# A change to a kernel

A Trainium2 kernel in raw Bass. Each change is traced through the code before it is run; then its result is given, and at the end why.

## The inputs

From the reference program:

~~~python
D_MODEL = 1024
BATCH = 1
SEQ = 256
DEPTH = 1
HEAD_DIM = 64
RMS_EPS = 1e-6
NEG_INF = -1e30
ATTN_SCALE = HEAD_DIM ** -0.5
POOL_WIDTH = 512
POOL_GROUPS = 4
POOL_GROUP_DIM = POOL_WIDTH // POOL_GROUPS
POOL_WINDOWS = (2, 4, 8, 16)
SWA_Q_HEADS = 8
SWA_KV_HEADS = 2
SWA_GROUP = SWA_Q_HEADS // SWA_KV_HEADS
SWA_WINDOW = 128
SWA_BLOCK = 128
SWA_WIDTH = SWA_Q_HEADS * HEAD_DIM
SWA_KV_WIDTH = SWA_KV_HEADS * HEAD_DIM
MOBA_HEADS = 8
MOBA_BLOCK = 256
MOBA_TOPK = 3
MOBA_Q_CHUNK = 64
MOBA_WIDTH = MOBA_HEADS * HEAD_DIM
N_BRANCH = 3
IN_SIZES = (POOL_WIDTH, POOL_WIDTH,
            SWA_WIDTH, SWA_KV_WIDTH, SWA_KV_WIDTH, SWA_WIDTH,
            MOBA_WIDTH, MOBA_WIDTH, MOBA_WIDTH, MOBA_WIDTH,
            N_BRANCH * D_MODEL)
IN_WIDTH = sum(IN_SIZES)
N_FOX_HEADS = 8
N_SB_HEADS = 8
FOX_WIDTH = N_FOX_HEADS * HEAD_DIM
SB_WIDTH = N_SB_HEADS * HEAD_DIM
N_GROUPS = 4
EXPERTS_PER_GROUP = 4
N_EXPERTS = N_GROUPS * EXPERTS_PER_GROUP
TOP_K_EXPERTS = 2
N_MOD = 6
def setup_inputs(seed=0):
    out = dict(first_inputs(seed))
    for name, value in second_inputs(seed + 1).items():
        if name != "x":
            out[name + "_2"] = value
    return out
def setup_inputs(seed=0):
    import zlib
    import numpy as np
    out = dict(_drawn_inputs(seed))
    spreads = {}
    factors = {'sink_logits': 8.0,
     'ada_b_2': 3.33,
     'norm1_g_2': 8.0,
     'b_forget_2': 8.0,
     'norm2_g_2': 5.529,
     'router_group_b_2': 8.0,
     'router_expert_b_2': 8.0,
     'final_g_2': 2.802}
    for name, (base, spread) in spreads.items():
        noise = np.random.default_rng([zlib.crc32(name.encode()), seed]).standard_normal(out[name].shape)
        drawn = base * np.exp(spread * noise) if base else spread * noise
        out[name] = jnp.asarray(drawn.astype(out[name].dtype))
    for name, factor in factors.items():
        out[name] = (out[name] * factor).astype(out[name].dtype)
    return out
~~~

## The kernel

This version passes the check below. Parts that the changes do not touch are left out, as marked.

~~~python
from contextlib import ExitStack
import numpy as np
import concourse.bass as bass
from concourse import mybir
F32 = mybir.dt.float32
F32R = mybir.dt.float32r
I32 = mybir.dt.int32
ALU = mybir.AluOpType
ACT = mybir.ActivationFunctionType
X = mybir.AxisListType.X
LN_EXP, SILU_SET = "natural_log_exp_and_others", "silu_and_others"
P = 128
T = 256
TT = T // P
D = 1024
KD = D // P
HD = 64
W512 = 512
EPS = 1e-6
# ... lines 20 to 41 left out
VEC = {}
# ... lines 43 to 72 left out
def plan():
# ... lines 74 to 251 left out
    steps.append(("scale", 3, 1))
# ... lines 253 to 264 left out
    places, before = [], {}
# ... lines 266 to 312 left out
STEPS, CHUNKS = plan()
UNITS = [s[1:] for s in STEPS if s[0] == "unit"]
# ... lines 315 to 336 left out
SPLITS = [s[1] for s in STEPS if s[0] == "split" and s[2] == pieces(s[1])[0] and s[1] != ROAMING]
HIGHS = [s[1:] for s in STEPS if s[0] == "split"]
DVE_LOWS = [s[1:] for s in STEPS if s[0] == "split_low"]
POOL_LOWS = [h for h in HIGHS if not low_on_dve(*h)]
Y_SPLITS = [s[1] for s in STEPS if s[0] == "y_split"]
# ... lines 342 to 348 stand in the diff
    x_in = a["x"][0]
    def chunk_source(c):
        if c == ("bkv",):
            return a["w_bkv"].rearrange("p (k n) -> p k n", k=KD)
        return a["chunks"][WIDE_CHUNKS.index(c)].rearrange("p (k n) -> p k n", n=D if c[0] == "proj" else W512)
    with ExitStack() as ctx:
        def sb(name, shape, dt=F32):
            return ctx.enter_context(nc.sbuf_tensor(name, shape, dt))
        def sem(name):
            return ctx.enter_context(nc.semaphore(name))
# ... lines 359 to 364 left out
        shared = dict(hT=[P, KD, T], work=[P, 6656], mixed=[P, 3, 4, T],
                      gates=[P, 24, T], fa_w=[P, KD, 8], fa_hi=[P, KD, 8], x_res=[P, TT, D],
                      sig=[P, 2, W512], fox_pick=[104, 8])
        ring = [two_names(f"ring{i}", [P, CHUNK]) for i in range(RING + 2)]
        hT, work, mixed, gates, fa_w, fa_hi, x_res, sig, fox_pick = (two_names(n, shape) for n, shape in shared.items())
        as_rounded = lambda ap: bass.AP(rounded[ap.tensor.name], ap.offset, ap.ap)
        was_rounded = lambda ap: as_rounded(ap).bitcast(F32)
        con = sb("con", [P, N_CON])
        vec = sb("vec", [P, N_VEC])
        gate_rows = sb("gate_rows", [P, 2, D])
        ada_acc = sb("ada_acc", [P, W512])
        attn = sb("attn", [P, 4, 384])
# ... lines 377 to 382 stand in the diff
        c_wide = sb("c_wide", [P, KD, 32])
        c_tmp = sb("c_tmp", [P, 2, KD])
        pw = sb("pw", [P, 4, P])
        pick = sb("pick", [P, 20])
        rbias = sb("rbias", [P, 20])
# ... lines 388 to 395 left out
        fin_g = sig[:, :, :].rearrange("p h n -> p (h n)")
        fox = sig[0:8, :, :].rearrange("p h n -> p (h n)").rearrange("p (r t) -> p r t", r=4)
        fox_split = sig[0:104, :, :].rearrange("p h n -> p (h n)")[:, 0:384]
        tmp = attn[:, :, :].rearrange("p b n -> p (b n)")[:, D:D + W512]
        logit_parts = [tmp[:, t * P:(t + 1) * P] for t in range(TT)]
        junk = attn[:, :, :].rearrange("p b n -> p (b n)")[:, 0:D]
# ... lines 402 to 420 left out
        y_high_pair = x_res[:, 1, :]
# ... lines 422 to 424 left out
        psum = ctx.enter_context(nc.psum_tensor("psum", [P, 8, W512], F32))
        bank = [psum[:, i, :] for i in range(8)]
        unit_bank, o_bank, score_bank, trans_bank = bank[0:3], bank[3], bank[4:6], bank[6:8]
        out_bank = bank[0:4]
        gu_bank, x_bank = bank[4:6], bank[6:8]
        norm_rows = psum[:, 4:6, :].rearrange("p h n -> p (h n)")
        n_late = UNITS.index(("wout", 2, 1, 0))
        def unit_bank_of(n):
            return unit_bank[n % 3] if n < n_late else bank[4 + (n - n_late) % 4]
# ... lines 434 to 441 left out
        fin1_loaded = sem("fin1_loaded")
        fin2_loaded = sem("fin2_loaded")
# ... lines 444 to 469 left out
        x1_ready = sem("x1_ready")
# ... lines 471 to 507 left out
        slotT_ready = sem("slotT_ready")
        y_high_ready = sem("y_high_ready")
        down_done = sem("down_done")
        gated_ready = sem("gated_ready")
# ... lines 512 to 520 stand in the diff
            return (act_evicted if evictor(u) == "act" else dve_evicted), evict_count(u)
        def sigmoids(first_tile, block):
            return [n for n, g in enumerate(SIGMOIDS) if g[1] == first_tile][block - 1 if first_tile < 16 else 0] + 1
        def wait_chunk(eng, c):
            n = CHUNKS.index(c)
# ... lines 526 to 529 left out
        def piece_of(c, q):
            n = CHUNK // (2 if c == ("bkv",) else 1) // SPLIT
            return slice(q * n, (q + 1) * n)
# ... lines 533 to 545 left out
        odd_places = ([ring[RING + 1][:, :]], [flat(gates[:, 8:24, :])],
                      [flat(hT[:, :, :]), mixed[:, 0:2].rearrange("p b k t -> p (b k t)")],
                      [flat(mixed[:, 2]), con[:, CON["mask_causal"].start:CON["mask_causal"].start + 2 * W512],
                       junk, ada_acc[:, :], pw[:, :, :].rearrange("p g n -> p (g n)")])
        def pair_parts(j, odd):
            places = odd_places[j] if odd and j < DOUBLED else [ring[slot_of(j)][:, :]]
            return [c.rearrange("p (k n) -> p k n", n=W512 if j < 4 else D) for c in places]
# ... lines 553 to 568 left out
        def _(sp):
            for t in range(TT):
                sp.dma_start(x_res[:, t, :], x_in[t * P:(t + 1) * P, :]).then_inc(x_loaded[t], 16)
            def load_small():
                sp.dma_start(con[:, P:N_CON], a["con"][:, P:N_CON]).then_inc(con_loaded, 16)
                with nc.allow_non_contiguous_dma(reason="few bytes"):
                    sp.dma_start(pw[:, :, :], a["pool_w"][0].rearrange("g c d -> c g d")).then_inc(small_loaded, 16)
                    sp.dma_start(fa_w[:, :, :].rearrange("p k n -> p (k n)"), a["fa_w"]).then_inc(small_loaded, 16)
                    sp.dma_start(rt_w[:, :, :].rearrange("p k n -> p (k n)"), a["router_w"]).then_inc(small_loaded, 16)
                sp.dma_start(gate_rows[:, :, :], a["gate_b"]).then_inc(gate_rows_loaded, 16)
            assert CHUNKS[0] == FIRST
            first = slot(FIRST).rearrange("p (k n) -> p k n", n=W512)
            for q in pieces(FIRST):
                rows = slice(q * KD // SPLIT, (q + 1) * KD // SPLIT)
                sp.dma_start(first[:, rows, :], chunk_source(FIRST)[:, rows, :]).then_inc(first_loaded[q], 16)
            for n, c in enumerate(CHUNKS):
# ... lines 585 to 589 left out
                if last_use:
                    sp.wait_ge(unit_done, last_use)
                src = chunk_source(c)
                dst = slot(c)[:, 0:src.shape[1] * src.shape[2]]
                sp.dma_start(dst.rearrange("p (k n) -> p k n", n=src.shape[2]), src)\
                  .then_inc(chunk_loaded[at], 16)
            def load(it, pair, odd, j, first=False):
                name, e = PAIR_LOADS[j]
                if first and not odd and j < RING:
                    sp.wait_ge(unit_done, SLOTS_LEFT[j][0])
                elif first and not odd:
                    assert slot_of(j) == RING + (SPLITS.index(("wout", 2, 0)) + 1) % 2
                    sp.wait_ge(unit_done, UNITS.index(("wout", 2, 1, 0)) + 1)
                elif first and j == 3:
                    sp.wait_ge(xn_ready, len(XN_NORMS))
                elif first:
                    sp.wait_ge(unit_done, UNITS.index(("wout", 2, 1, 1)) + 1)
                elif j < DOUBLED:
                    sp.wait_ge(gu_done, it * 2 - 3 + j // 2)
                else:
                    sp.wait_ge(down_done, it * 2 - 1 + j - DOUBLED)
                w = a[name][bass.ds(pair * 2 + e, 1)].rearrange("e p (k n) -> p (e k) n", n=W512 if j < 4 else D)
                at = 0
                for i, part in enumerate(pair_parts(j, odd)):
                    n = part.shape[1]
                    if first and odd and j == 2 and i == 0:
                        sp.wait_ge(unit_done, UNITS.index(("logit", 1)) + 1)
                    if first and odd and j == 3 and i == 3:
                        sp.wait_ge(unit_done, UNITS.index(("mod", 2 * N_MOD - 1)) + 1)
                    if not (first and odd and j == 3 and i in EARLY_PARTS):
                        sp.dma_start(part, w[:, at:at + n]).then_inc(pair_sem(j, odd), 16)
                    at += n
            EARLY_PARTS = (1, 4)
            def load_early(parts):
# ... lines 624 to 626 left out
                for i in parts:
                    at = sum(place.shape[1] for place in places[:i])
                    sp.dma_start(places[i], w[:, at:at + places[i].shape[1]]).then_inc(pair_sem(3, 1), 16)
# ... lines 630 to 633 left out
            def load_rest_of_round(r):
# ... lines 635 to 640 left out
                with sp.Fori(1, PAIRS // 2 - 1) as two_pairs:
# ... lines 642 to 645 left out
            sp.wait_ge(unit_done, UNITS.index(("mix", 1)) + 1)
            load_early(EARLY_PARTS[1:])
            load(0, 0, 0, 1, True)
            sp.wait_ge(scores_masked, 32)
# ... lines 650 to 653 left out
            sp.wait_ge(rounds_ready, 1)
            rounds = sp.value_load(n_rounds[0:1, 0:1], min_val=1, max_val=T // SLOTS)
            with sp.If(rounds > 1):
                with sp.Fori(1, rounds) as r:
                    load_some(r * PAIRS, 0, 0, gates_0 + gates_1 + downs)
# ... lines 659 to 668 stand in the diff
            def product(out, a, b, start, stop):
                nc.tensor.matmul(out, a[0], b[0], start=start, stop=False, skip_group_check=True)
                nc.tensor.matmul(out, a[0], b[1], start=False, stop=False, skip_group_check=True)
                return nc.tensor.matmul(out, a[1], b[0], start=False, stop=stop, skip_group_check=True)
            def x_parts(k, at, n):
# ... lines 674 to 687 left out
            def unit(n, u, halves):
# ... lines 689 to 696 left out
                if kind == "hT":
                    _, norm, t, half = u
                    pe.wait_ge(xn_ready, XN_NORMS.index(((0, 2)[norm], t)) + 1)
# ... lines 700 to 930 left out
            def scatter(odd, t, half):
                cols = slice(half * W512, (half + 1) * W512)
                for y in (y_high_pair, y_pair):
                    last = nc.tensor.matmul(out_bank[2 * t + half], as_rounded(slotT[odd][:, t * P:(t + 1) * P]),
                                            as_rounded(y[:, cols]), start=False, stop=True, skip_group_check=True)
                return last
# ... lines 937 to 962 left out
            def expert_pair(it, before, odd):
# ... lines 964 to 983 left out
                for t in range(TT):
                    for half in range(2):
                        last = scatter(1 - odd, t, half)
# ... lines 987 to 1004 left out
                    last.then_inc(down_done, 1)
            with pe.Fori(0, rounds) as r:
                with pe.Fori(0, PAIRS // 2) as two_pairs:
                    for odd in range(2):
# ... lines 1009 to 1018 stand in the diff
            def link(ins):
                links[0] += 1
                ins.then_inc(act_chain, 1)
                act_e.wait_ge(act_chain, links[0])
# ... lines 1023 to 1026 left out
            nc.scalar.preload_act_table_set(LN_EXP)
            act_e.wait_ge(vec_loaded, 16)
            nc.scalar.activation(c_tmp[:, 0, :], vec[:, VEC["c"]], ACT.Exp, scale=-1.0).then_inc(c_exp, 1)
            def norm_half(n, t):
                if t == 0:
                    nc.scalar.preload_act_table_set(LN_EXP)
                act_e.wait_ge(*evicted(("wout", 1 if n == 1 else 2, t, 0)))
                nc.scalar.activation(junk[:, 0:W512], x_res[:, t, 0:W512], ACT.Square,
# ... lines 1035 to 1052 stand in the diff
                nc.scalar.activation(junk[:, 0:x.shape[1]], x, ACT.Square, accum_out=s[:, 0:1]).then_inc(sumsq_ready, 1)
                act_e.wait_ge(sumsq_ready, i + 1)
                if (n, t) in HALF_NORMS:
                    act_e.wait_ge(half_mean_ready, HALF_NORMS.index((n, t)) + 1)
                link(nc.scalar.activation(s[:, 2:3], s[:, 0:1], ACT.Ln, scale=1.0 / D, bias=eps))
                nc.scalar.activation(s[:, 3:4], s[:, 2:3], ACT.Exp, scale=-0.5).then_inc(guess_ready, 1)
            def unit(n, u):
                b = unit_bank_of(n)
                kind = u[0]
                if evictor(u) == "dve":
# ... lines 1063 to 1068 left out
                    if u in HI_UNITS:
# ... lines 1070 to 1073 left out
                        for k in range(4):
                            f, src = 4 * half + k, b[:, k * P:(k + 1) * P]
                            if kind == "mT" or u[1] == 0:
                                if k == 0:
                                    dst = merged_hi if kind == "mT" else hT
                                    last = nc.scalar.activation(as_rounded(dst[:, f:f + 4, t * P:(t + 1) * P]),
                                                                b.rearrange("p (k t) -> p k t", k=4), ACT.Copy)
                            else:
                                last = nc.scalar.activation(as_rounded(hT[:, f, t * P:(t + 1) * P]), src, ACT.Identity,
                                                            scale=aff[:, 0, f:f + 1], bias=mod[:, f // 4, f % 4:f % 4 + 1])
# ... lines 1084 to 1086 left out
                if kind == "fm":
                    dst = dict(cq=qm, ck=km, bq=qs, ax=pool_x, qa=qm, ka=km, qb=qs, kb=kb2)[u[1]]
                    scale = HD ** -0.5 if u[1] in ("cq", "bq", "qa", "qb") else 1.0
                    last = nc.scalar.activation(dst[:, 2 * u[2]:2 * u[2] + 2, :].rearrange("p n t -> p (n t)"), b,
                                                ACT.Copy, scale=scale)
                elif kind == "tm":
# ... lines 1093 to 1097 left out
                    last = nc.scalar.activation(dst, b, ACT.Copy)
                elif kind == "ada":
                    if u[1] >= 1:
                        act_e.wait_ge(unit_done, UNITS.index(("mod", u[1] - 1)) + 1)
                    last = nc.scalar.activation(ada_acc[:, :], b, ACT.Copy)
                elif kind == "bkv":
                    last = nc.scalar.activation(kvs, b[:, :], ACT.Copy)
                elif kind == "fa":
                    last = nc.scalar.activation(fox[:, 0, :], b[0:8, 0:T], ACT.Identity,
                                                bias=vec[0:8, VEC["b_forget"]])
                elif kind == "xT":
                    last = nc.scalar.activation(hT[:, 0:4, u[1] * P:(u[1] + 1) * P], b.rearrange("p (k t) -> p k t", k=4), ACT.Copy)
                elif kind == "FT":
                    last = nc.scalar.activation(foxT[:, :, :].rearrange("p t h -> p (t h)"), b[:, 0:16], ACT.Copy)
                last.then_inc(act_evicted, 1)
            def probs(h):
                s = score[:, h % 2, :]
                if h < 24:
                    st = hstat[:, h % 2, :]
                    act_e.wait_ge(max_ready, h + 1)
                    if 8 <= h < 16:
                        nc.scalar.activation(st[:, 4:6], st[:, 0:2], ACT.Exp, bias=vec[:, VEC["sink"]][:, h - 8:h - 7])
                    nc.scalar.activation(s[:, 0:P], s[:, 0:P], ACT.Exp, bias=st[:, 0:1], accum_out=st[:, 2:3])
                    nc.scalar.activation(s[:, P:384], s[:, P:384], ACT.Exp, bias=st[:, 1:2], accum_out=st[:, 3:4])\
                      .then_inc(exp_done, 1)
                else:
# ... lines 1124 to 1130 left out
                    link(nc.scalar.activation(z, z, ACT.Exp, scale=-1.0))
                    nc.scalar.activation(z, z, ACT.Ln, bias=1.0).then_inc(exp_done, 1)
            def turned(h):
# ... lines 1134 to 1136 left out
                if h < 24:
                    nc.scalar.activation(probT[:, h % 2, :], trans_bank[h % 2][:, 0:384], ACT.Copy)\
                      .then_inc(pt_evicted, 1)
                else:
                    act_e.wait_ge(stick_ready, h - 23)
                    nc.scalar.activation(probT[:, h % 2, :], score[:, h % 2, :], ACT.Exp).then_inc(pt_evicted, 1)
            def sigmoid(first_tile):
# ... lines 1144 to 1149 left out
                if block == 2:
                    nc.scalar.preload_act_table_set(LN_EXP)
            gates_made = [0]
            def split(c, q):
# ... lines 1154 to 1165 left out
                nc.scalar.activation(as_rounded(high_piece(c, q)), src[:, piece_of(c, q)], ACT.Copy).then_inc(chunk_hi, 1)
            def y_split(br):
# ... lines 1168 to 1170 left out
                nc.scalar.activation(as_rounded(y_high[br]), y_low[br], ACT.Copy).then_inc(y_hi, 1)
            def load_final_g(i):
                if i == 0:
                    act_e.wait_ge(*evicted(SILU_UNITS[-1]))
                    act_e.dma_start(fin_g, a["fin1"]).then_inc(fin1_loaded, 16)
                else:
                    act_e.wait_ge(scores_done, 12)
                    act_e.wait_ge(scores_masked, 24)
                    act_e.dma_start(fin_g, a["fin2"]).then_inc(fin2_loaded, 16)
            def xn_scaled(n, t):
                act_e.wait_ge(rstd_ready, t + 1)
                nc.scalar.activation(xn[:, t, :], x_res[:, t, :], ACT.Identity,
                                     scale=stat[:, NORMS.index((n, t)), 7:8]).then_inc(xn_ready, 1)
            def fa_split():
                act_e.wait_ge(small_loaded, 16 * 3)
                nc.scalar.activation(as_rounded(fa_hi[:, :, :]), fa_w[:, :, :], ACT.Copy).then_inc(fa_hi_ready, 1)
            def logf():
                act_e.wait_ge(act_evicted, evict_count(("fa",)))
                link(nc.scalar.activation(fox[:, 1, :], fox[:, 0, :], ACT.Abs))
                link(nc.scalar.activation(fox[:, 2, :], fox[:, 1, :], ACT.Exp, scale=-1.0))
                nc.scalar.activation(fox[:, 1, :], fox[:, 2, :], ACT.Ln, bias=1.0).then_inc(fox_log, 1)
            n = 0
            for s in STEPS:
# ... lines 1194 to 1196 left out
                elif s[0] == "norm":
                    norm(s[1], s[2])
# ... lines 1199 to 1210 left out
                elif s[0] == "route":
                    act_e.wait_ge(group_shifted, 1)
                    nc.scalar.activation(rt[:, 100:140], rt[:, 100:140], ACT.Exp).then_inc(group_exp, 1)
            def xg_half(it):
                act_e.wait_ge(gather_done, it * 2 + 1)
                for k in range(4):
                    last = nc.scalar.activation(xg[:, k, :], x_bank[0][:, k * P:(k + 1) * P], ACT.Identity,
                                                scale=aff[:, 1, k:k + 1],
                                                bias=mod[:, 6:8, :].rearrange("p c j -> p (c j)")[:, k:k + 1])
                last.then_inc(xg_act, 1)
            xg_half(0)
            nc.scalar.preload_act_table_set(SILU_SET)
            act_e.wait_ge(rounds_ready, 1)
            rounds = act_e.value_load(n_rounds[0:1, 0:1], min_val=1, max_val=T // SLOTS)
            with act_e.Fori(0, rounds) as r:
                with act_e.Fori(0, PAIRS) as pair:
# ... lines 1227 to 1231 left out
                    nc.scalar.activation(actT.rearrange("p k s -> p (k s)"), gu_bank[1], ACT.Copy)\
# ... lines 1233 to 1235 left out
                    for half in range(2):
                        cols = slice(half * W512, (half + 1) * W512)
                        if half == 0:
                            act_e.wait_ge(gated_ready, it * 2 + 3)
                            act_e.wait_ge(gated_left, it + 1)
# ... lines 1241 to 1248 stand in the diff
                if s[0] == "split" and not low_on_dve(*s[1:]):
                    _, c, q = s
                    pool_e.wait_ge(chunk_hi, HIGHS.index((c, q)) + 1)
                    w, piece = slot(c), piece_of(c, q)
                    nc.gpsimd.tensor_tensor(as_rounded(w[:, piece]), w[:, piece], was_rounded(high_piece(c, q)), ALU.subtract)\
                      .then_inc(chunk_split_pool, 1)
        @block.vector
        def _(dve):
            v = nc.vector
            links = [0]
            def link(ins):
                links[0] += 1
                ins.then_inc(dve_chain, 1)
                dve.wait_ge(dve_chain, links[0])
            v.memset(one_row, 1.0).then_inc(one_row_ready, 1)
            dve.wait_ge(c_exp, 1)
            link(v.tensor_scalar(c_tmp[:, 1, :], c_tmp[:, 0, :], 1.0, None, ALU.add))
            link(v.reciprocal(c_tmp[:, 0, :], c_tmp[:, 1, :]))
            link(v.memset(c_wide[:, :, :], 0.0))
            v.tensor_tensor(c_wide[:, :, 0], c_tmp[:, 0, :], vec[:, VEC["c"]], ALU.mult).then_inc(c_ready, 1)
            def picks():
                dve.wait_ge(ident_loaded, 16)
                picked = hstat[0:104, 0, 0:8]
                link(v.tensor_reduce(picked, ident[0:104, :].rearrange("p (b j) -> p j b", b=4)[:, 0:8, :], X, ALU.add))
                v.tensor_scalar(as_rounded(fox_pick[:, :]), picked, -1.0, None, ALU.mult)
                v.tensor_reduce(pick[:, :], ident.rearrange("p (b j) -> p j b", b=4)[:, 0:20, :], X, ALU.add)
            def norm_half(n, t):
                s = stat[:, NORMS.index((n, t)), :]
                dve.wait_ge(half_sumsq_ready, HALF_NORMS.index((n, t)) + 1)
                v.tensor_scalar(s[:, 8:9], s[:, 6:7], 1.0 / D, EPS, ALU.mult, ALU.add).then_inc(half_mean_ready, 1)
            def norm(n, t):
                if n not in (0, 3):
                    scale(n, t)
            def scale(n, t):
                i = NORMS.index((n, t))
                s = stat[:, i, :]
                dve.wait_ge(sumsq_ready, i + 1)
                eps = EPS
# ... lines 1287 to 1289 left out
                v.tensor_scalar(s[:, 1:2], s[:, 0:1], 1.0 / D, eps, ALU.mult, ALU.add).then_inc(ms_ready, 1)
# ... lines 1291 to 1293 left out
                link(v.tensor_scalar(s[:, 4:5], y, y, s[:, 1:2], ALU.mult, ALU.mult))
                link(v.tensor_scalar(s[:, 5:6], s[:, 4:5], -0.5, 1.5, ALU.mult, ALU.add))
                last = v.tensor_tensor(s[:, 7:8], y, s[:, 5:6], ALU.mult)
                if n == 3:
                    last.then_inc(rstd_ready, 1)
# ... lines 1299 to 1311 stand in the diff
                        v.scalar_tensor_tensor(xn[:, t, :], x_res[:, t, :], rstd, norm_rows, ALU.mult, ALU.mult)\
                         .then_inc(xn_ready, 1)
                        return
                    if n == 2:
                        dve.wait_ge(x1_ready, 2 * t + 2)
                    v.tensor_scalar(xn[:, t, :], x_res[:, t, :], rstd, None, ALU.mult).then_inc(xn_ready, 1)
            def unit(n, u):
# ... lines 1319 to 1323 left out
                if kind == "fm":
# ... lines 1325 to 1327 left out
                    v.tensor_tensor(flat(z), b, sig[:, i % 2, :], ALU.mult).then_inc(dve_evicted, 1)
# ... lines 1329 to 1332 left out
                if kind == "hT" and u[1] == 0:
                    _, _, t, half = u
                    rows, cols = slice(4 * half, 4 * half + 4), slice(t * P, (t + 1) * P)
                    last = v.tensor_tensor(as_rounded(hT_lo[:, rows, cols]), b.rearrange("p (k t) -> p k t", k=4),
                                           was_rounded(hT[:, rows, cols]), ALU.subtract)
                elif kind == "hT":
# ... lines 1339 to 1341 left out
                    for k in range(4):
                        f = 4 * half + k
                        last = v.tensor_scalar(hT_lo[:, f, t * P:(t + 1) * P], b[:, k * P:(k + 1) * P], aff[:, 0, f:f + 1],
                                               mod[:, f // 4, f % 4:f % 4 + 1], ALU.mult, ALU.add)
                    link(last)
                    rows = slice(4 * half, 4 * half + 4), slice(t * P, (t + 1) * P)
# ... lines 1348 to 1355 left out
                elif kind == "mix":
                    dve.wait_ge(*evicted(("fm", "az", 1)))
                    for j in range(2):
                        g = 2 * u[1] + j
                        y = mixed[:, 2, g, :]
                        last = v.scalar_tensor_tensor(y, b[:, j * T:(j + 1) * T], vec[:, VEC["pool_scale"]][:, g:g + 1],
                                                      y, ALU.mult, ALU.mult)
                elif kind == "mod":
                    c = u[1]
                    if c // 2 in (2, 5):
                        dve.wait_ge(gate_rows_loaded, 16)
                        row = gate_rows[:, c // 2 == 5, (c % 2) * W512:(c % 2 + 1) * W512]
                        last = v.tensor_tensor(row, b[:, :], row, ALU.add)
                    else:
                        bias = vec[:, VEC["ada_b"]][:, 4 * c:4 * c + 4]
                        last = v.tensor_tensor(mod[:, c, :], b[:, 0:4], bias, ALU.add)
                elif kind == "proj":
# ... lines 1373 to 1376 left out
                    last = v.tensor_tensor(at(br), b, at(br), ALU.mult)
                    if br not in "cf":
                        link(last)
                        dst, one, two = dict(b="bbc", a="aab", s="ffs")[br]
                        last = v.tensor_tensor(at(dst), at(one), at(two), ALU.add)
                elif kind == "wout":
                    _, blk, t, half = u
                    x = x_res[:, t, half * W512:(half + 1) * W512]
                    if blk == 1:
                        last = v.tensor_tensor(x, b[:, :], x, ALU.add)
                    else:
                        dve.wait_ge(dve_evicted, evict_count(u) - 1)
                        link(v.tensor_tensor(tmp, b[:, :], gate_rows[:, 0, half * W512:(half + 1) * W512], ALU.mult))
                        last = v.tensor_tensor(x, x, tmp, ALU.add)
                elif kind == "xT":
                    last = v.tensor_copy(hT[:, 4:8, u[1] * P:(u[1] + 1) * P], b.rearrange("p (k t) -> p k t", k=4))
                elif kind == "rbias":
                    last = v.tensor_tensor(rbias[:, :], b[:, 0:20], vec[:, VEC["router_b"]], ALU.add)
# ... lines 1395 to 1397 left out
                elif kind == "pick":
# ... lines 1399 to 1401 left out
                    rstd = stat[:, NORMS.index((3, t)), 7:8]
# ... lines 1403 to 1442 left out
            def mods(i):
# ... lines 1444 to 1446 left out
                v.scalar_tensor_tensor(aff[:, i, :], mod[:, c:c + 2, :].rearrange("p c j -> p (c j)"), 1.0, g,
                                       ALU.add, ALU.mult).then_inc(mods_ready, 1)
            def masked(h):
# ... lines 1450 to 1461 left out
                else:
                    v.tensor_tensor(s, b[:, 0:384], mask, ALU.add).then_inc(scores_masked, 1)
            def probs(p):
# ... lines 1465 to 1481 left out
                for h in pair:
                    s, st = score[:, h % 2, :], hstat[:, h % 2, :]
                    dve.wait_ge(exp_done, h + 1)
                    if h < 24:
# ... lines 1486 to 1489 left out
                        v.tensor_scalar(s[:, P:384], s[:, P:384], st[:, 7:8], None, ALU.mult).then_inc(probs_ready, 1)
                    else:
                        z = soft[:, h % 2, :]
                        v.scalar_tensor_tensor(z, s, 0.0, z, ALU.max, ALU.add).then_inc(probs_ready, 1)
# ... lines 1494 to 1499 left out
            def outputs(p):
# ... lines 1501 to 1503 left out
                if p < 8:
                    if p in (0, 4):
                        dve.wait_ge(*evicted(("fm", "cz" if p == 0 else "bz", 1)))
                    v.tensor_tensor(y, o_bank[:, 0:T], y, ALU.mult).then_inc(o_evicted, 1)
# ... lines 1508 to 1545 left out
            def route():
# ... lines 1547 to 1563 left out
                v.tensor_tensor(sel, two, top.unsqueeze(2).to_broadcast([P, 8, 4]), ALU.mult).then_inc(sel_ready, 1)
# ... lines 1565 to 1567 left out
                link(v.tensor_tensor(ed, ed, two, ALU.mult))
                link(v.tensor_reduce(esum, ed, X, ALU.add))
                v.reciprocal(gsum, gsum)
                link(v.reciprocal(f, esum))
                link(v.tensor_tensor(f, f, top, ALU.mult))
                link(v.tensor_tensor(f.rearrange("p (t g) -> p t g", t=TT), f.rearrange("p (t g) -> p t g", t=TT),
                                     gsum.unsqueeze(2).to_broadcast([P, TT, 4]), ALU.mult))
                comb = rt[:, 1000:1036].rearrange("p (t e) -> p t e", t=TT)
                for t in range(TT):
                    last = v.tensor_tensor(comb[:, t, 0:16].rearrange("p (g e) -> p g e", e=4), ed[:, 4 * t:4 * t + 4, :],
                                           f[:, 4 * t:4 * t + 4].unsqueeze(2).to_broadcast([P, 4, 4]), ALU.mult)
                link(last)
                link(v.tensor_copy(comb[:, :, 16:18], comb[:, :, 0:2]))
            def slots():
# ... lines 1582 to 1587 left out
                link(v.tensor_reduce(r[:, 3:4], r[:, 0:3], X, ALU.add))
                v.tensor_scalar(n_rounds[:, :], r[:, 3:4], 1.0, None, ALU.add).then_inc(rounds_ready, 1)
# ... lines 1590 to 1595 left out
            for s in STEPS:
# ... lines 1597 to 1599 left out
                elif s[0] not in ("begin", "residual", "xn", "S", "split", "y_split", "sigmoid", "load_final_g"):
                    dict(norm_half=norm_half, split_low=split_low, y_split_low=y_split_low, fa_split=fa_split, norm=norm, P=probs, T=turned, V=outputs, pool=pool, mods=mods, logf=logf,
                         zero=zero, scale_router=scale_router, picks=picks, scale=scale, route=route, slots=slots)[s[0]](*s[1:])
            def xg_half(it):
                dve.wait_ge(gather_done, it * 2 + 2)
                for k in range(4, KD):
                    last = v.tensor_scalar(xg[:, k, :], x_bank[1][:, (k - 4) * P:(k - 3) * P], aff[:, 1, k:k + 1],
                                           mod[:, 7, k - 4:k - 3], ALU.mult, ALU.add)
# ... lines 1608 to 1610 left out
            def combined(it, pair, first=False):
# ... lines 1612 to 1614 left out
                v.tensor_tensor(combine, onehot, columns(comb, pair), ALU.mult).then_inc(combine_ready, 1)
            def slots_turned(it, odd):
                dve.wait_ge(combT_done, it + 1)
                turned = x_bank[0][:, 0:T]
                for e in range(2):
                    v.tensor_reduce(weight[HD:P, e:e + 1], turned[e * SLOTS:(e + 1) * SLOTS, :], X, ALU.add)
# ... lines 1621 to 1630 left out
            def expert_pair(it, pair, odd):
# ... lines 1632 to 1635 left out
                for e in range(2):
                    dve.wait_ge(silu_done, it * 2 + e + 1)
                    v.scalar_tensor_tensor(act[e * SLOTS:(e + 1) * SLOTS, :], sil[HD:P, e, :], weight[HD:P, e:e + 1],
                                           gu_bank[e][HD:P, :], ALU.mult, ALU.mult).then_inc(act_ready, 1)
# ... lines 1640 to 1642 left out
                for e in range(2):
                    dve.wait_ge(down_done, it * 2 + e + 1)
                    rows = slice(e * SLOTS, (e + 1) * SLOTS)
                    left = v.tensor_tensor(y_pair[rows, 0:W512], gu_bank[e][0:HD, :], gate_rows[0:HD, 1, 0:W512], ALU.mult)
                    if e == 1:
                        left.then_inc(gated_left, 1)
                    v.tensor_tensor(y_pair[rows, W512:D], gu_bank[e][HD:P, :], gate_rows[HD:P, 1, W512:D], ALU.mult)\
                     .then_inc(gated_ready, 1)
                for half in range(2):
                    cols = slice(half * W512, (half + 1) * W512)
                    dve.wait_ge(y_high_ready, it * 2 + half + 3)
                    v.tensor_tensor(as_rounded(y_pair[:, cols]), y_pair[:, cols], was_rounded(y_high_pair[:, cols]), ALU.subtract)\
                     .then_inc(y_ready, 1)
            with dve.Fori(0, rounds) as r:
                with dve.Fori(0, PAIRS // 2) as two_pairs:
                    for odd in range(2):
                        expert_pair(r * PAIRS + two_pairs * 2 + odd, two_pairs * 2 + odd, odd)
# ... lines 1660 to 1667 stand in the diff
    if c[0] == "ada":
        w, at = inp["ada_w_2"], c[1] * W512
    elif c == ("proj", "b"):
        return inp["w_proj_b"][0].reshape(2, 4, HD, D).transpose(1, 0, 2, 3).reshape(W512, D)
    elif c[0] == "proj":
# ... lines 1673 to 1677 left out
    elif c[0] in ("bq", "bz"):
        w = inp["w_in"][0][:, IN1[c[0]]:IN1[c[0]] + W512]
        return w.reshape(D, 2, 4, HD).transpose(0, 2, 1, 3).reshape(D, W512)
    elif c[0] in IN1 or c[0] in IN2:
# ... lines 1682 to 1686 left out
def kernel(**inputs):
# ... lines 1688 to 1695 left out
    vec = np.concatenate([np.full((P, 1), EPS, np.float32), columns(inp["norm_g"]), columns(inp["norm1_g_2"]), columns(inp["norm2_g_2"]),
                          columns(inp["c_2"]), columns(inp["pool_scale"]), columns(inp["ada_b_2"]), forget,
                          rows(inp["sink_logits"].reshape(2, 4).T), rows(router_b)], 1)
    ada_b = inp["ada_b_2"].reshape(N_MOD, D)
# ... lines 1700 to 1706 left out
    arrays["norm_row"] = np.ascontiguousarray(inp["norm_g"].reshape(1, D))
# ... lines 1708 to 1715 left out
    out = nc.dram_tensor("out", (1, T, D), F32, kind="ExternalOutput").ap()
# ... lines 1717 to 1719 left out
~~~

## The check

Each version is built for the chip and then run in the instruction-level simulator with its race detector on. The run must end, and the outputs must be finite and agree with the reference within bounds. A version can fail by a data race, a semaphore race, a deadlock, NaN or inf, wrong values, a read of memory that it has not written, or a refusal by the build. The simulator fills memory that was never written with NaN and refuses most reads of bytes that still belong to an earlier tile.

## Change 1, to the kernel above

~~~diff
--- before.py
+++ after.py
@@ -342,7 +342,7 @@
 HI_UNITS = [u for u in UNITS if u[0] in ("mT", "hT")]
 SILU_UNITS = [u for u in UNITS if u[0] == "fm" and u[1] in SILU]
 SIGMOIDS = [s for s in STEPS if s[0] == "sigmoid"]
-NORMS = [s[1:] for s in STEPS if s[0] == "norm"] + [(4, 0), (4, 1)]
+NORMS = [s[1:] for s in STEPS if s[0] == "norm"]
 HALF_NORMS = [s[1:] for s in STEPS if s[0] == "norm_half"]
 XN_NORMS = [s for s in NORMS if s[0] in (0, 2, 3)]
 def two_block_kernel(nc, a, out):
@@ -377,6 +377,7 @@
         score = attn[:, 0:2, :]
         probT = attn[:, 2:4, :]
         stat = sb("stat", [P, 10, 9])
+        last_stat = stat[:, 8:10, :]
         hstat = sb("hstat", [P, 2, 12])
         mod = sb("mod", [P, 2 * N_MOD, 4])
         aff = sb("aff", [P, 2, KD])
@@ -512,9 +513,16 @@
         gated_left = sem("gated_left")
         y_ready = sem("y_ready")
         scatter_done = sem("scatter_done")
-        tile_done = sem("tile_done")
+        part_done = sem("part_done")
+        part_squared = sem("part_squared")
+        half_mean_done = sem("half_mean_done")
+        mean_done = sem("mean_done")
+        guess_done = sem("guess_done")
+        rstd_done = sem("rstd_done")
+        weighted = sem("weighted")
         residuals_done = sem("residuals_done")
-        out_ready = sem("out_ready")
+        left_ready = sem("left_ready")
+        right_ready = sem("right_ready")
         stored = sem("stored")
         block = ctx.enter_context(nc.Block())
         def evicted(u):
@@ -659,10 +667,8 @@
                     load_some(r * PAIRS + 1, 1, 1, gates_0 + gates_1)
                     load_rest_of_round(r)
             for t in range(TT):
-                for half in range(2):
-                    cols = slice(half * W512, (half + 1) * W512)
-                    sp.wait_ge(out_ready, 2 * t + half + 1)
-                    sp.dma_start(out[0][t * P:(t + 1) * P, cols], x_res[:, t, cols]).then_inc(stored, 16)
+                sp.wait_ge(left_ready, t + 1)
+                sp.dma_start(out[0][t * P:(t + 1) * P, 0:W512], x_res[:, t, 0:W512]).then_inc(stored, 16)
             sp.wait_ge(stored, 16 * 2 * TT)
         @block.tensor
         def _(pe):
@@ -1009,10 +1015,10 @@
                         expert_pair(r * PAIRS + two_pairs * 2 + odd, r * (PAIRS // 2) + two_pairs, odd)
             pe.wait_ge(y_ready, rounds * (2 * PAIRS) + 1)
             for t in range(TT):
-                scatter(1, t, 0)
+                scatter(1, t, 0).then_inc(part_done, 1)
             pe.wait_ge(y_ready, rounds * (2 * PAIRS) + 2)
             for t in range(TT):
-                scatter(1, t, 1).then_inc(tile_done, 1)
+                scatter(1, t, 1).then_inc(part_done, 1)
         @block.scalar
         def _(act_e):
             links = [0]
@@ -1035,18 +1041,14 @@
                                      accum_out=stat[:, NORMS.index((n, t)), 6:7]).then_inc(half_sumsq_ready, 1)
             def norm(n, t):
                 i = NORMS.index((n, t))
-                if (n, t) == (4, 0):
-                    nc.scalar.preload_act_table_set(LN_EXP)
                 if n == 0:
                     act_e.wait_ge(x_loaded[t], 16)
                 elif n in (1, 3):
                     act_e.wait_ge(*evicted(("wout", 1 if n == 1 else 2, t, 1)))
-                elif n == 2:
+                else:
                     act_e.wait_ge(x1_ready, 2 * t + 2)
-                else:
-                    act_e.wait_ge(tile_done, t + 1)
                 s = stat[:, i, :]
-                x = x_res[:, t, :] if n < 4 else psum[:, 2 * t:2 * t + 2, :].rearrange("p h n -> p (h n)")
+                x = x_res[:, t, :]
                 eps = vec[:, VEC["eps"]]
                 if (n, t) in HALF_NORMS:
                     x, eps = x[:, W512:D], s[:, 8:9]
@@ -1241,8 +1243,25 @@
                         else:
                             act_e.wait_ge(gated_ready, it * 2 + 4)
                         nc.scalar.activation(as_rounded(y_high_pair[:, cols]), y_pair[:, cols], ACT.Copy).then_inc(y_high_ready, 1)
+            nc.scalar.preload_act_table_set(LN_EXP)
+            for half in range(2):
+                for t in range(TT):
+                    act_e.wait_ge(part_done, 2 * half + t + 1)
+                    nc.scalar.activation(junk[:, 0:W512], bank[2 * t + half], ACT.Square,
+                                         accum_out=last_stat[:, t, half:half + 1]).then_inc(part_squared, 1)
             for t in range(TT):
-                norm(4, t)
+                row = last_stat[:, t, :]
+                act_e.wait_ge(part_squared, TT + t + 1)
+                act_e.wait_ge(half_mean_done, t + 1)
+                link(nc.scalar.activation(row[:, 3:4], row[:, 1:2], ACT.Ln, scale=1.0 / D, bias=row[:, 2:3]))
+                nc.scalar.activation(row[:, 4:5], row[:, 3:4], ACT.Exp, scale=-0.5).then_inc(guess_done, 1)
+            for t in range(TT):
+                act_e.wait_ge(rstd_done, t + 1)
+                act_e.wait_ge(weighted, TT + t + 1)
+                right = x_res[:, t, W512:D]
+                nc.scalar.activation(right, right, ACT.Copy, scale=last_stat[:, t, 8:9]).then_inc(right_ready, 1)
+                act_e.wait_ge(right_ready, t + 1)
+                act_e.dma_start(out[0][t * P:(t + 1) * P, W512:D], right).then_inc(stored, 16)
         @block.gpsimd
         def _(pool_e):
             for s in STEPS:
@@ -1299,13 +1318,12 @@
                     return
                 link(last)
                 rstd = s[:, 7:8]
-                if n in (1, 4):
-                    dve.wait_ge(fin1_loaded if n == 1 else fin2_loaded, 16)
-                    x = x_res[:, t, :] if n == 1 else psum[:, 2 * t:2 * t + 2, :].rearrange("p h n -> p (h n)")
+                if n == 1:
+                    dve.wait_ge(fin1_loaded, 16)
                     for half in range(2):
                         cols = slice(half * W512, (half + 1) * W512)
-                        v.scalar_tensor_tensor(x_res[:, t, cols], x[:, cols], rstd, fin_g[:, cols], ALU.mult, ALU.mult)\
-                         .then_inc(x1_ready if n == 1 else out_ready, 1)
+                        v.scalar_tensor_tensor(x_res[:, t, cols], x_res[:, t, cols], rstd, fin_g[:, cols], ALU.mult, ALU.mult)\
+                         .then_inc(x1_ready, 1)
                 else:
                     if n == 0:
                         dve.wait_ge(norm_rows_ready, 1)
@@ -1660,8 +1678,34 @@
                 dve.wait_ge(onehot_ready, r * PAIRS + PAIRS + 1)
                 v.tensor_scalar(pos, pos, -float(SLOTS), None, ALU.add).then_inc(pos_moved, 1)
                 dve.wait_ge(pos_moved, r + 1)
+            def weigh_part(t, half):
+                dve.wait_ge(part_done, 2 * half + t + 1)
+                cols = slice(half * W512, (half + 1) * W512)
+                v.tensor_tensor(x_res[:, t, cols], bank[2 * t + half], fin_g[:, cols], ALU.mult).then_inc(weighted, 1)
+            dve.wait_ge(fin2_loaded, 16)
             for t in range(TT):
-                norm(4, t)
+                weigh_part(t, 0)
+            for t in range(TT):
+                row = last_stat[:, t, :]
+                dve.wait_ge(part_squared, t + 1)
+                v.tensor_scalar(row[:, 2:3], row[:, 0:1], 1.0 / D, EPS, ALU.mult, ALU.add).then_inc(half_mean_done, 1)
+            for t in range(TT):
+                weigh_part(t, 1)
+            for t in range(TT):
+                row = last_stat[:, t, :]
+                y = row[:, 4:5]
+                dve.wait_ge(half_mean_done, t + 1)
+                dve.wait_ge(part_squared, TT + t + 1)
+                v.tensor_scalar(row[:, 5:6], row[:, 1:2], 1.0 / D, row[:, 2:3], ALU.mult, ALU.add).then_inc(mean_done, 1)
+                dve.wait_ge(guess_done, t + 1)
+                dve.wait_ge(mean_done, t + 1)
+                link(v.tensor_scalar(row[:, 6:7], y, y, row[:, 5:6], ALU.mult, ALU.mult))
+                link(v.tensor_scalar(row[:, 7:8], row[:, 6:7], -0.5, 1.5, ALU.mult, ALU.add))
+                v.tensor_tensor(row[:, 8:9], y, row[:, 7:8], ALU.mult).then_inc(rstd_done, 1)
+                dve.wait_ge(rstd_done, t + 1)
+                left = x_res[:, t, 0:W512]
+                dve.wait_ge(weighted, t + 1)
+                v.tensor_scalar(left, left, row[:, 8:9], None, ALU.mult).then_inc(left_ready, 1)
 def by_partition(w):
     return np.ascontiguousarray(w.reshape(-1, P, w.shape[1]).transpose(1, 0, 2).reshape(P, -1))
 def chunk_weights(inp, c):
~~~

### Trace

1. The hunks in order.
 - `NORMS` loses (4,0) and (4,1).
 - `last_stat = stat[:, 8:10, :]` is new.
 - Semaphores: two go (`tile_done`, `out_ready`) and nine come.
 - SP stores only left halves, on `left_ready`.
 - PE increments `part_done` after every final `scatter`.
 - ACT `norm` loses its n==4 arms.
 - ACT tail: four squares, each of one bank, into `junk[:, 0:W512]`, then Ln/Exp per t, then right-half scaling and stores.
 - DVE `scale` loses n==4.
 - DVE tail: `weigh_part`, half mean, Newton step, left-half scaling.

2. Statistics rows. Do `last_stat` rows 8 and 9 overlap a live norm? `stat` is `[P, 10, 9]`. The old list placed (4,0),(4,1) last, and the old final rows fit the ten-row tensor, so eight remain at rows 0 to 7. Columns used are 0..8, inside 9. Each is written before it is read: 0 and 1 by the squares, 2 by the half mean, 3 and 4 by ACT, 5 to 8 by DVE.

3. `part_done` counts. PE runs (t0,h0)=1, (t1,h0)=2, (t0,h1)=3, (t1,h1)=4. Both readers wait `2 * half + t + 1`, giving 1,2,3,4 for the same pairs. `scatter` writes `out_bank[2 * t + half]`, which is `bank[2 * t + half]`: banks 0, 2, 1, 3. PE completes matmuls in program order by the Trainium skill (TensorE), and each increment sits on the second matmul, so the count means that bank's sum is done.

4. Overwriting `x_res` while PE reads. `y_high_pair = x_res[:, 1, :]`. `weigh_part(1, 0)` writes its left half at `part_done` 2, when both left scatters have finished; `weigh_part(1, 1)` writes the right at 4. That holds. Does `weigh_part(0, 0)`, released at 1, hit `y_pair`, still read by scatter(1,1,0)? The definition of `y_pair` is left out. The removed code wrote all of `x_res[:, 0, :]` after `tile_done` 1, while scatter(1,1,1) could still read `y_pair[:, 512:]`; it passed, so `y_pair` is evidently not there.

5. `junk` as a weight place. `odd_places[3]` contains `junk`, holding down weights of odd pairs. The first square follows `part_done` 1, which on PE follows every down matmul. The old tail wrote the same area at an equivalent point.

6. Arithmetic. Column 2 is left/D + EPS. Ln takes right·(1/D) plus that bias; Exp with -0.5 gives the guess. Column 5 is the same mean on DVE, and columns 6 to 8 form y·(1.5 − 0.5·y²·m). Left and right halves are both (sum·fin_g)·rstd. The values match the removed formula.

7. Waits on the small operands. `part_squared` runs 1,2 for left and 3,4 for right; ACT waits 3,4 before Ln, DVE waits 1,2 for the half mean and 3,4 for column 5. `half_mean_done` 1,2 guards column 2 on both engines. `guess_done` guards column 4 and `mean_done` column 5. Columns 6 and 7 pass through `link`, and `rstd_done` covers 8 on both engines.

8. Stores. `weighted` runs (0,0)=1,(1,0)=2,(0,1)=3,(1,1)=4. ACT waits 3,4 for right halves and DVE 1,2 for left. ACT waits `right_ready` before its DMA; SP waits `left_ready`. Four DMAs add 64 to `stored`, and only the full total `16 * 2 * TT` is waited on, so sharing the semaphore is harmless.

9. Cycle? DVE increments every `y_ready` before its tail, so PE finishes all four scatters. ACT squares need only PE; the half means need squares; Ln needs those; Newton needs Exp; right scaling needs Newton. No edge turns back.

10. Operand legality. `weigh_part` has one PSUM input and one SBUF input on VectorE, which is allowed. `ACT.Copy` takes a `[P,1]` scale; ACTIVATE accepts pointer scale operands, and nothing printed forbids it with Copy. The semaphore total is left out.

11. Same-bank reads. At `part_done` 1, ACT issues `nc.scalar.activation(junk[:, 0:W512], bank[2 * t + half], ACT.Square` on bank 0, all 128 partitions. At the same count DVE issues `v.tensor_tensor(x_res[:, t, cols], bank[2 * t + half], fin_g[:, cols], ALU.mult)` on bank 0. What separates them? ACT's wait names only `part_done`; DVE's too. No ACT semaphore precedes `weigh_part(t, 0)`, and no DVE semaphore precedes the square. The same pair meets again on bank 2. For the right halves DVE first waits `part_squared` 1 and 2, which says nothing about squares 3 and 4, so banks 1 and 3 are open too. The Trainium skill (PSUM) states that a ScalarE read with a VectorE read of one bank and quadrant raises a collision and can return wrong data. The removed tail had DVE read only after ACT's `sumsq_ready`. This one stands.

12. `junk` written four times. Squares 1 to 4 all write `junk[:, 0:W512]`, and between them ACT waits only on PE's `part_done`; no ACT completion is waited on. The old `norm` put `act_e.wait_ge(sumsq_ready, i + 1)` after each square. Elsewhere a same-engine rewrite is ordered explicitly: `link(v.memset(c_wide[:, :, :], 0.0))` before the write into `c_wide[:, :, 0]`, and `dve.wait_ge(dve_evicted, evict_count(u) - 1)` before `tmp` is rewritten. ScalarE's queue is FIFO, and nobody reads `junk`, so the numbers do not suffer, but completion order is not waited for.

13. Weighing. Values, counts and progress hold. The unordered ACT and DVE reads of banks 0 to 3 are the leading fault, starting at bank 0 as soon as `part_done` is 1; the repeated `junk` writes come second and fall under the same heading. Doubt remains on whether the check reports a read against a read, or a same-queue rewrite. The forecast is a data race, a PSUM bank conflict first.

Verdict before the run: it fails with a data race (chance of passing: 42 in 100).

### Result

The version failed with a data race.

~~~text
PsumBankConflict: PSUM bank conflict (core 0): DVE READ(psum) and the earlier Activation READ(psum) both use PSUM bank 0, partitions 0-31, and nothing orders them: the earlier instruction is Activation instruction #470 and engine DVE is only synchronized with Activation instructions through #469.
Prior Instruction I-5199 : ACT Activation wait:S[part_done]>=1 out=[dt.float32@attn_set:[[1536, 128], [1, 512]], dt.float32@stat_set+72:[[90, 128], [1, 1]]] in=[dt.float32@psum_set:[[4096, 128], [1, 512]], 0, 1, 0] func=ActivationFunctionType.Square  update:S[part_squared]++1
Current Instruction I-6577 : DVE TensorTensor wait:S[part_done]>=1 out=[dt.float32@x_res_set:[[2048, 128], [1, 512]]] in=[dt.float32@psum_set:[[4096, 128], [1, 512]], dt.float32@sig_set:[[1024, 128], [1, 512]]] op=AluOpType.mult  update:S[weighted]++1
~~~

## Trying a fix

Step 11 found it: ACT's square I-5199 and DVE's weighing I-6577 both read bank 0 after only `part_done` 1. DVE needs `part_squared` at `2 * half + t + 1`, for all four banks. Step 12's repeated `junk` writes receive a completion wait too.

~~~diff
--- before.py
+++ after.py
@@ -1250,4 +1250,5 @@
                     nc.scalar.activation(junk[:, 0:W512], bank[2 * t + half], ACT.Square,
                                          accum_out=last_stat[:, t, half:half + 1]).then_inc(part_squared, 1)
+                    act_e.wait_ge(part_squared, 2 * half + t + 1)
             for t in range(TT):
                 row = last_stat[:, t, :]
@@ -1681,4 +1682,5 @@
             def weigh_part(t, half):
                 dve.wait_ge(part_done, 2 * half + t + 1)
+                dve.wait_ge(part_squared, 2 * half + t + 1)
                 cols = slice(half * W512, (half + 1) * W512)
                 v.tensor_tensor(x_res[:, t, cols], bank[2 * t + half], fin_g[:, cols], ALU.mult).then_inc(weighted, 1)
~~~

The squares count 1, 2, 3, 4 on banks 0, 2, 1, 3, in the order of the weighings, so each DVE read follows the square of its own bank. The squares wait only on PE and on their own completion, so no cycle arises. Each `junk` rewrite follows the previous one. The remaining risk is an overlap with the left-out place of `y_pair`, or another late fault in the new tail. A pass is likely. Chance of passing: 87 in 100.

The patched version passed the check.

The pass confirms that the bank reads are now ordered: DVE weighs each of banks 0, 2, 1 and 3 only after ACT's square of it. The patched version was not run on a chip. The patch cures the fault and gives up DVE weighing a bank ahead of its square. ACT also no longer issues a square before the previous one completes; no run tested that `junk` wait alone, so its need is unproven.

## Why change 1 failed

The PSUM page decides it: two engines may not access one bank and quadrant at once, reads included. A shared wait on TensorE orders each reader after the scatter, but not one reader against the other. Before the change `dve.wait_ge(sumsq_ready, i + 1)` supplied that order for each tile.

A chip would be harmed when the reads overlap: the page measures `PSUM_COLLISION`, status 1004 and wrong data. This kernel on a chip: not run.

The trace in hindsight. Step 11 decided it, with the right bank, engines and waits. Its "No ACT semaphore precedes `weigh_part(t, 0)`" and "no DVE semaphore precedes the square" are too wide: in the expert loop DVE waited on `y_high_ready`, and ACT on `gated_ready`; neither covers a square or a weighing.

Step 5's "holding down weights of odd pairs" is false: `odd_places[j]` serves only `j < DOUBLED`, where a reload waits on `gu_done`, so `junk` holds weights of those products; the reloads of the others wait on `down_done`. Its "at an equivalent point" is loose: the old first square waited for `tile_done` 1, the third final scatter, while the new one waits for the first. Both points follow the expert loop on PE, so its conclusion stands.

The message's `stat_set+72` confirms step 2's row 8 (8 × 9). Step 4 inferred where `y_pair` lies from a pass, with its definition left out.

Step 12's `junk` rewrite was not named by the message. The patched version orders it with `act_e.wait_ge(part_squared, 2 * half + t + 1)` after each square. Whether the checker would report the rewrite alone: not run.

To carry over. When a change lets two engines access the same PSUM bank in the same 32-partition quadrant, look for an order between the two, bank by bank: a shared wait on TensorE does not order two readers against each other, and two reads can collide too.
